# A change to a kernel

A Trainium2 kernel in raw Bass. Each change is traced through the code before it is run; then its result is given, and at the end why.

## The inputs

From the reference program:

~~~python
D_MODEL = 1024
BATCH = 1
SEQ = 512
DEPTH = 2
N_BRANCHES = 4
BRANCH_WIDTH = D_MODEL // 4
HEAD_DIM = 64
N_HEADS = BRANCH_WIDTH // HEAD_DIM
HGRN_CHUNK = 64
IDX_HEADS = 8
IDX_DIM = 32
TOPK_MAX = 256
Q_BLOCK = 128
ROPE_THETA = 10000.0
RWKV_W_LORA = 32
RWKV_A_LORA = 32
RWKV_V_LORA = 32
RWKV_G_LORA = 64
RWKV_COLS = 3 * BRANCH_WIDTH + RWKV_W_LORA + RWKV_A_LORA + RWKV_G_LORA
D_FF = 4 * D_MODEL
NORM_EPS = 1e-6
RWKV_GN_EPS = 64e-5
MASK_VALUE = -1e30
COL_SIZES = (
    BRANCH_WIDTH, BRANCH_WIDTH, BRANCH_WIDTH, BRANCH_WIDTH,
    BRANCH_WIDTH, BRANCH_WIDTH, BRANCH_WIDTH,
    IDX_HEADS * IDX_DIM, IDX_DIM, IDX_HEADS,
    RWKV_COLS,
    BRANCH_WIDTH, BRANCH_WIDTH, BRANCH_WIDTH, N_HEADS,
    N_BRANCHES * D_MODEL,
)
IN_COLS = sum(COL_SIZES)
kernel_name = 'hybrid_gated_hgrn2_dsa_rwkv7_fox'
F32 = jnp.float32
_drawn_inputs = setup_inputs
def setup_inputs(seed: int = 0) -> dict:
    key = jax.random.key(seed)
    ks = jax.random.split(key, 32)
    W = BRANCH_WIDTH
    def nrm(k, shape, scale):
        return scale * jax.random.normal(k, shape, F32)
    def gain(k, n):
        return 1.0 + nrm(k, (DEPTH, n), 0.02)
    return {
        'x': nrm(ks[0], (BATCH, SEQ, D_MODEL), 1.0),
        'norm_mix_pre': gain(ks[1], D_MODEL),
        'norm_mix_post': gain(ks[2], D_MODEL),
        'norm_mlp_pre': gain(ks[3], D_MODEL),
        'norm_mlp_post': gain(ks[4], D_MODEL),
        'w_in': nrm(ks[5], (DEPTH, D_MODEL, IN_COLS), D_MODEL ** -0.5),
        'w_branch': nrm(ks[6], (DEPTH, N_BRANCHES, W, D_MODEL), W ** -0.5),
        'w_out': nrm(ks[7], (DEPTH, D_MODEL, D_MODEL), D_MODEL ** -0.5),
        'hgrn_lb_logits': nrm(ks[8], (DEPTH, W), 1.0),
        'hgrn_norm_w': gain(ks[9], HEAD_DIM),
        'fox_f_bias': 2.0 + nrm(ks[10], (DEPTH, N_HEADS), 0.5),
        'rwkv_mu': jax.random.uniform(ks[11], (DEPTH, RWKV_COLS), F32),
        'rwkv_w0': -3.0 + nrm(ks[12], (DEPTH, W), 1.0),
        'rwkv_w2': nrm(ks[13], (DEPTH, RWKV_W_LORA, W), 0.5 * RWKV_W_LORA ** -0.5),
        'rwkv_a0': nrm(ks[14], (DEPTH, W), 0.5),
        'rwkv_a2': nrm(ks[15], (DEPTH, RWKV_A_LORA, W), RWKV_A_LORA ** -0.5),
        'rwkv_g2': nrm(ks[16], (DEPTH, RWKV_G_LORA, W), RWKV_G_LORA ** -0.5),
        'rwkv_k_k': 0.85 + nrm(ks[17], (DEPTH, W), 0.05),
        'rwkv_k_a': 1.0 + nrm(ks[18], (DEPTH, W), 0.05),
        'rwkv_r_k': nrm(ks[19], (DEPTH, N_HEADS, HEAD_DIM), 0.1),
        'rwkv_ln_w': gain(ks[20], W),
        'rwkv_ln_b': nrm(ks[21], (DEPTH, W), 0.02),
        'rwkv_v0': nrm(ks[22], (DEPTH - 1, W), 0.5),
        'rwkv_v1': nrm(ks[23], (DEPTH - 1, W, RWKV_V_LORA), W ** -0.5),
        'rwkv_v2': nrm(ks[24], (DEPTH - 1, RWKV_V_LORA, W), RWKV_V_LORA ** -0.5),
        'w_up': nrm(ks[25], (DEPTH, D_MODEL, D_FF), D_MODEL ** -0.5),
        'w_down': nrm(ks[26], (DEPTH, D_FF, D_MODEL), D_FF ** -0.5),
    }
def setup_inputs(seed=0):
    import zlib
    import numpy as np
    out = dict(_drawn_inputs(seed))
    spreads = {}
    factors = {'norm_mlp_pre': 2.72,
     'norm_mlp_post': 2.907,
     'hgrn_norm_w': 13.517,
     'rwkv_ln_w': 19.107,
     'rwkv_ln_b': 18.539,
     'norm_mix_post': 2.749,
     'fox_f_bias': 5.521,
     'rwkv_r_k': 4.058}
    for name, (base, spread) in spreads.items():
        noise = np.random.default_rng([zlib.crc32(name.encode()), seed]).standard_normal(out[name].shape)
        drawn = base * np.exp(spread * noise) if base else spread * noise
        out[name] = jnp.asarray(drawn.astype(out[name].dtype))
    for name, factor in factors.items():
        out[name] = (out[name] * factor).astype(out[name].dtype)
    return out
~~~

## The kernel

This version passes the check below. Parts that the changes do not touch are left out, as marked.

~~~python
import numpy as np
import concourse.bass as bass
from concourse import mybir
from contextlib import ExitStack
LAYERS, T, D = 2, 512, 1024
P = 128
KT = D // P
W = D // 4
HD = 64
H = W // HD
NT = T // P
FT = W // P
IH, IDIM, TOPK = 8, 32, min(256, T // 4)
# ... lines 14 to 17 left out
CH = KT * P
CHM = CH + FT * P
SLOTS, AHEAD = 4, 3
# ... lines 21 to 55 left out
CHUNKS = MLP_CHUNK0 + 16 * QUARTERS
# ... lines 57 to 60 left out
SLOT = [(c + sum(CHUNK_OF[k] <= c for k in SKIPPED)) % SLOTS for c in range(CHUNKS + AHEAD + 1)]
# ... lines 62 to 69 left out
def schedule():
    reach, taken, gated = {}, {}, {}
    at = 0
    def place(key, steps, limit):
        nonlocal at
        at = max(at, min(at + steps, END[INDEX[limit]]))
# ... lines 76 to 79 left out
        at = max(at, end)
# ... lines 81 to 83 left out
    for lv in range(8):
# ... lines 85 to 110 left out
        for lv in range(1, 7):
# ... lines 112 to 148 left out
LEVELS = [2 ** i for i in range(7)]
# ... lines 150 to 188 left out
    def at(self, layer, k):
        return self.handle, layer * self.per_layer + k
    def up(self, times=1):
        self.count += times
        return self.handle, 1
def trunk_kernel(nc, x_in, wproj, wmerge, wrest, par_in, con_in, mask_in, rope_in, out):
# ... lines 195 to 197 left out
    MUL, ADD, SUB = ALU.mult, ALU.add, ALU.subtract
    ctx = ExitStack()
    with ctx:
# ... lines 201 to 209 left out
        whi = sb("w_hi", [P, SLOTS, CH], f32r)
        wlo0 = nc.sbuf_base
        wraw = sb("w_raw", [P, SLOTS, CH])
        assert nc.sbuf_base == wlo0 + SLOTS * CH * 4
        wlo = nc.alloc_sbuf_tensor_at("w_lo", [P, SLOTS, CH], f32r, offset=wlo0)
# ... lines 215 to 230 left out
        st = sb("st", [P, FT, HD])
# ... lines 232 to 236 left out
        ps = [ctx.enter_context(nc.psum_tensor(f"bank{i}", [P, 512], f32)) for i in range(8)]
        def S(i, half=None):
            v = slab[:, i, :].rearrange("p (t n) -> p t n", t=FT)
            return v if half is None else v[:, half, :]
        def C(name, lo=0, hi=P, n=P):
            return con[lo:hi, CC[name]:CC[name] + n]
# ... lines 243 to 250 left out
        def halves(ap, n, half):
            return ap.rearrange("p (b two n) -> p b two n", two=2, n=n)[:, :, half, :]
        def packed(ap, n):
            return ap.rearrange("p (b n) -> p b n", n=n)
# ... lines 255 to 283 left out
        w_split = signal("weights_split", CHUNKS)
# ... lines 285 to 309 left out
        a_sc = signal("a_scores_ready", 8 * NT)
        a_sc_used = signal("a_scores_taken", 8 * NT)
# ... lines 312 to 328 left out
        b_ix = signal("b_index_scores_ready", IH * 3)
        b_relu = signal("b_relu_done", IH * 3)
        b_acc = signal("b_index_scores_used", IH * 3)
        b_iwc = signal("b_index_weights_copied", 1)
        at_lg = signal("logits_ready", 32)
        at_mx = signal("logits_masked", 32)
# ... lines 335 to 337 left out
        at_pt = signal("probs_taken", 32)
        at_pv = signal("attention_ready", 2 * NT)
        at_o = signal("attention_taken", 2 * NT)
# ... lines 341 to 363 left out
        c_m = signal("c_pairwise_ready", 6 * NT)
        c_mu = signal("c_pairwise_masked", 6 * NT)
# ... lines 366 to 439 left out
        def _(pe):
# ... lines 441 to 443 left out
            with pe.Fori(0, LAYERS) as L:
# ... lines 445 to 453 left out
                def begin(d):
                    name, i, kind, _ = DENSE[d]
                    c = CHUNK_OF[d]
                    if kind == "br":
                        n = int(name[-1])
                        if i == 0:
                            pe.wait_ge(*(y_ready.at(L, n // 2 + 1) if n % 2 == 0 else at_o.at(L, (n // 2 + 1) * NT)))
                    if kind == "tm" or d == 0:
                        c += i == 0
                    if d == FIRST_OF[CHUNK_OF[d]]:
                        pe.wait_ge(*w_split.at(L, c + 1))
# ... lines 465 to 467 left out
                def dense(place_):
                    for s_ in range(step[0], REACH[place_]):
                        d = sum(e <= s_ for e in END)
                        name, i, kind, _ = DENSE[d]
                        k = s_ - (END[d - 1] if d else 0)
                        c = CHUNK_OF[d]
                        src = u if name in RAW or name == "out" else hn
                        if k == 0:
                            begin(d)
                        if name == "bs":
                            pe.wait_ge(*h_norm.at(L, k + 1))
                        if name == "out" and i == 0:
                            pe.wait_ge(*m_split.at(L, k + 1))
                        o_ = bank(d)
                        if kind == "tm":
                            tt = 2 * i + k // 4
                            pair = SLOT[c - i]
                            for k_ in (2 * (k % 4), 2 * (k % 4) + 1):
                                ins = product3(o_[:, (tt % 2) * W:(tt % 2 + 1) * W].rearrange("p (a n) -> p a n", a=2),
                                               [h[:, k_, tt * P:(tt + 1) * P] for h in src],
                                               [w[:, pair:pair + 2, k_ * P:(k_ + 1) * P] for w in wsp], k_ == 0, k_ == KT - 1)
                        elif kind == "br":
                            ins = product3(o_[:, :], weights(c, i % 4 * FT + k), [v[:, int(name[-1]) % 2, k, :] for v in y],
                                           k == 0, k == FT - 1)
                        else:
                            ins = product3(o_[:, :], weights(c, k), [v[:, k, :] for v in src], k == 0, k == KT - 1)
                        if s_ + 1 == END[d]:
                            ins.then_inc(*dense_done.up())
                    step[0] = REACH[place_]
                def enter():
                    begin(0)
                    begin(1)
                    for k in range(KT):
# ... lines 501 to 506 left out
                        ins = mm(ps[4][:, :], C("ones"), xsq[:, k, :], start=k == 0, stop=k == KT - 1)
                    ins.then_inc(*sumsq.up())
                    step[0] = END[1]
                def norm_total(j, b, first):
                    pe.wait_ge(*added.at(L, (j + 1) // 2 * (KT - 2)))
                    mm(ps[b][:, :], C("ones"), rstd[:, :], start=first, stop=False)
                    pe.wait_ge(*squared.at(L, (j + 1) * KT))
# ... lines 514 to 548 stand in the diff
                        for j in range(i // H + 1):
# ... lines 550 to 559 stand in the diff
                pe.wait_ge(*rstd_done.at(L, 1))
                for tt in range(NT):
                    ins = pe.transpose(ps[7][:, tt * P:(tt + 1) * P], rstd[:, tt * P:(tt + 1) * P], C("ident"))
                ins.then_inc(*rstd_tr.up())
                dense("A")
                pe.wait_ge(*rstd_col.at(L, 1))
                E, k_ = S(5), S(1)
# ... lines 567 to 587 stand in the diff
                    if c == 0:
                        pe.wait_ge(*a_sc_used.at(L, 8 * NT))
                    else:
                        pe.wait_ge(*a_tr_used.at(L, c))
                    for t in range(FT):
                        ins = pe.transpose(ps[4][:, t * P:(t + 1) * P], S(5)[:, t, c * P:(c + 1) * P], C("ident"))
                    ins.then_inc(*a_tr.up())
                    dense(("a_keys", c + 1))
                AT = [slab[:, 16 + c // 2, (c % 2) * T:(c % 2 + 1) * T] for c in range(NT)]
                v_ = slab[:, 4, :].rearrange("p (c n) -> p c n", c=NT)
                kh_ = slab[:, 7, :].rearrange("p (c n) -> p c n", c=NT)
                pe.wait_ge(*act_took.at(L, TAKEN_BY["act"][INDEX[("ai", 1)]]))
                for c in range(NT):
                    pe.wait_ge(*a_st.at(L, c + 1))
# ... lines 602 to 613 stand in the diff
                        ins = mm(ps[6][lo:lo + HD, t * HD:(t + 1) * HD], kh_[:, c, h * HD:(h + 1) * HD],
                                 v_[:, c, h * HD:(h + 1) * HD], start=True, stop=True)
                    ins.then_inc(*a_su.up())
                    dense(("a_chunk", c))
                dense(("a_norm", 0))
                pe.wait_ge(*a_sq.at(L, 2))
                for t in range(FT):
                    mm(ps[4 + t][:, :], C("blk"), S(19, t), start=True, stop=True).then_inc(*a_ss.up())
# ... lines 622 to 628 left out
                for r, (src, t, con_name) in enumerate(((8, 0, "roth"), (8, 1, "roth"), (9, 0, "roth"), (9, 1, "roth"),
# ... lines 630 to 632 left out
                    mm(ps[4 + r % 2][:, :], C(con_name), S(src, t), start=True, stop=True).then_inc(*b_rot.up())
                    dense(("b_rope", r))
                mm(ps[6][:, :], C("rep", 0, IDIM), small[0:IDIM, :], start=True, stop=True).then_inc(*b_rep.up())
                pe.wait_ge(*b_rope.at(L, 5))
# ... lines 637 to 654 stand in the diff
                pe.wait_ge(*at_o.at(L, NT))
                dense("c_start")
                pe.wait_ge(*c_act.at(L, 1))
                pe.wait_ge(*par_loaded.at(L, 32))
                i_ = 0
                for lo, hi in ((0, 32), (32, 64)):
                    for t in range(FT):
                        mm(ps[4 + i_ % 4][:, :], lora[lo:hi, t * P:(t + 1) * P], S(15, 0)[lo:hi, :], start=True, stop=True)\
# ... lines 663 to 675 left out
                for t in range(FT):
                    pe.wait_ge(*c_sq.at(L, t + 1))
                    mm(ps[6 + t][:, :], C("blk"), S(5, t), start=True, stop=True).then_inc(*c_ss.up())
                dense(("c_prep", 2))
                for t in range(FT):
                    pe.wait_ge(*c_vgs.at(L, 2))
                    pe.wait_ge(*c_sq.at(L, 3 + t))
                    mm(ps[4 + t][:, :], C("blk"), S(0, t), start=True, stop=True).then_inc(*c_ss.up())
# ... lines 684 to 686 left out
                for src in (8, 5, 14):
                    for half in range(2):
                        if n_tr >= 4:
                            pe.wait_ge(*c_tru.at(L, n_tr - 3))
                        for cc in range(2):
                            for t in range(FT):
                                ins = pe.transpose(ps[4 + n_tr % 4][:, cc * 256 + t * P:cc * 256 + (t + 1) * P],
                                                   S(src)[:, t, (2 * half + cc) * P:(2 * half + cc + 1) * P], C("ident"))
# ... lines 695 to 697 left out
                RT, AA, KK, BB = S(6), S(7), S(8), S(5)
                tm = [slab[:, i, :].rearrange("p (c n) -> p c n", c=NT) for i in (1, 2, 4)]
# ... lines 700 to 718 stand in the diff
                    for lv in range(1, 7):
                        if lv > 1:
                            pe.wait_ge(*c_xxu.at(L, 11 * c + 2 * (lv - 1)))
                        n = LEVELS[lv]
                        for h in range(H):
                            hs, hh = slice(h * P, (h + 1) * P), slice(h * HD, (h + 1) * HD)
                            ins = mm(packed(ps[4][:, hh], n), LTm[:, hs], halves(X_[:, hs], n, 0), start=True, stop=True)
# ... lines 726 to 729 left out
                        if lv < 6:
                            for h in range(H):
                                hs, hh = slice(h * P, (h + 1) * P), slice(h * HD, (h + 1) * HD)
                                ins = mm(packed(ps[5][:, hh], n), XT_[:, hs], halves(PP[:, hs], n, 0), start=True, stop=True)
                            ins.then_inc(*c_xx.up())
                        for h in range(H):
                            hs, hh = slice(h * P, (h + 1) * P), slice(h * HD, (h + 1) * HD)
                            ins = mm(packed(ps[6][:, hh], n), PP[:, hs], halves(XT_[:, hs], n, 1), start=True, stop=True)
# ... lines 738 to 748 stand in the diff
                    pe.wait_ge(*c_xxu.at(L, 11 * c + 11))
                    for h in range(H):
                        hs = slice(h * HD, (h + 1) * HD)
                        ins = mm(ps[5][:, hs], XT_[:, h * P:(h + 1) * P], R_[:, hs], start=True, stop=True)
                    ins.then_inc(*c_u.up())
                    dense(("c_out", c, 1))
# ... lines 755 to 772 stand in the diff
                pe.wait_ge(*c_st.at(L, NT + 1))
                for t in range(FT):
                    mm(ps[4 + t][:, :], C("blk"), S(3, t), start=True, stop=True).then_inc(*c_mean.up())
                dense(("c_norm", 0))
                for t in range(FT):
# ... lines 778 to 780 left out
                    mm(ps[6 + t][:, :], C("blk"), S(5, t), start=True, stop=True).then_inc(*c_var.up())
# ... lines 782 to 800 left out
                def quarter(q, times, extra=lambda j: None):
                    def unit(j, k, src):
                        return product3(ps[j % 4][:, :], weights(MLP_CHUNK0 + j, k), [v[:, k, :] for v in src], k == 0, k == KT - 1)
                    def ready(j):
                        pe.wait_ge(*w_split.at(L, q * 16 + (MLP_CHUNK0 + j + 1)))
# ... lines 806 to 808 left out
                    for k in range(KT):
                        pe.wait_ge(*h_ready.at(L, KT + k + 1))
                        for j in range(2):
                            ins = unit(j, k, hn)
                            if k == KT - 1:
                                ins.then_inc(*dense_done.up(times))
                    for j in range(2, 16):
# ... lines 816 to 820 left out
                        ins.then_inc(*dense_done.up(times))
                        extra(j)
                def eps_term(j):
                    if j == 10:
                        pe.wait_ge(*xsummed.at(L, KT - 1))
                        mm(ps[4][:, :], C("ones"), xsq[:, 0, :], start=True, stop=True).then_inc(*sumsq.up())
# ... lines 827 to 834 left out
        def _(act):
# ... lines 836 to 853 left out
            with act.Fori(0, LAYERS) as L:
# ... lines 855 to 891 left out
                def take_steps(steps, split_steps=0):
                    while place[0] < MLP0 and END[place[0]] <= steps:
# ... lines 894 to 896 left out
                        if by == "act":
                            act.wait_ge(*dense_done.at(L, d + 1))
                            b_ = ps[(BANK0 + d) % 4][:, :]
# ... lines 900 to 902 left out
                            elif name == "out":
                                if i > 4:
                                    act.wait_ge(*added.at(L, i - 4))
                                fn(tmp[:, i % 4, :] if i else rstd[:, :], b_, ACT.Square).then_inc(*squared.up())
# ... lines 907 to 934 left out
                def attention(which, pt):
                    base = 16 * which
                    def transposed(i):
                        b = i // H
                        act.wait_ge(*at_tr.at(L, base + i + 1))
# ... lines 940 to 957 stand in the diff
                    if b == 0 and which:
                        act.wait_ge(*dense_done.at(L, INDEX[("branch1", KT - 1)] + 1))
                    fn(y[0][:, 1, :, b * P:(b + 1) * P], ps[7][:, b % 2 * 256:b % 2 * 256 + 256].rearrange("p (t n) -> p t n", t=FT),
                       ACT.Copy).then_inc(*y_hi.up())
# ... lines 962 to 984 left out
                E = slab[:, 5, :]
                act.wait_ge(*a_diff.at(L, 1))
                fn(E, E, ACT.Exp).then_inc(*a_exp.up())
                take("A")
                take(("a_level", 0))
                for lv in range(1, 8):
                    if lv > 1:
                        act.wait_ge(*a_diff.at(L, lv))
                        fn(E, E, ACT.Exp).then_inc(*a_exp.up())
# ... lines 994 to 1021 left out
                fn(iw[:, :, :], ps[7][:, :].rearrange("p (t n) -> p t n", t=NT)[:, :, SM_IW:SM_IW + IH], ACT.Copy,
                   scale=1.0 / 16.0).then_inc(*b_iwc.up())
                for r in range(1, 7):
                    take(("b_rope", r))
                n_ix = 0
                for b in range(1, NT):
                    for j in range(IH):
                        n = (b + 1) * P
# ... lines 1030 to 1036 stand in the diff
                attention(0, 0)
                take("C")
                act.wait_ge(*c_mix.at(L, 1))
# ... lines 1040 to 1072 left out
                X_, XT_, R_ = c_halves[4:7]
                for c in range(NT):
                    take(("c_mask", c))
                    for k_ in range(11):
                        act.wait_ge(*c_xx.at(L, 11 * c + k_ + 1))
                        n = LEVELS[k_ // 2 + 1]
                        tgt, bk, side = (X_, 5, 0) if k_ % 2 == 0 and k_ < 10 else (XT_, 6, 1)
                        fn(halves(tgt, n, side), packed(ps[bk][:, 0:256], n), ACT.Copy).then_inc(*c_xxu.up())
# ... lines 1081 to 1108 left out
                fn(s5, s5, ACT.Ln, bias=C("ones", SM_F, SM_F + H, 1)).then_inc(*d_ln.up())
# ... lines 1110 to 1125 left out
                def split_ahead(q, j, times):
                    c = MLP_CHUNK0 + (j + AHEAD) % 16
                    s_ = (j + AHEAD) % SLOTS
                    assert SLOT[c] == s_
                    act.wait_ge(w_arrived[s_], L * (16 * LOADS[s_]) + q * 64 + 16 * (LOADED[c] + 4 * ((j + AHEAD) // 16)))
                    fn(whi[:, s_, :], wraw[:, s_, :], ACT.Copy).then_inc(*w_hi_done.up(times))
                def relu_and_split(q, j, times):
                    split_ahead(q, j, times)
                    if j < 8:
# ... lines 1135 to 1137 left out
                        fn(tmp[:, j % 4, :], ps[j % 4][:, :], ACT.Relu).then_inc(*relu_done.up(times))
# ... lines 1139 to 1152 left out
        def _(pool):
            pool.memset(v1st[:, :, :], 0.0).then_inc(cleared, 1)
            for c in (1, 2):
                pool.wait_ge(w_hi_done.handle, c + 1)
                if c == 2:
                    pool.wait_ge(w_split.handle, 2)
                pool.tensor_tensor(wlo[:, c, :], wraw[:, c, :], whi[:, c, :].bitcast(f32), SUB).then_inc(w_split.handle, 1)
            with pool.Fori(0, LAYERS) as L:
# ... lines 1161 to 1167 stand in the diff
                    if m > 1:
                        pool.wait_ge(*added.at(L, first + m - 1))
                    pool.tensor_tensor(rstd[:, :], rstd[:, :], tmp[:, m % 4, :], ADD).then_inc(*added.up())
# ... lines 1171 to 1180 left out
                pool.wait_ge(*m_split.at(L, KT))
                pool.sem_inc(carrier, 1)
                pool.memset(acc[:, :, :], 0.0).then_inc(*acc0.up())
# ... lines 1184 to 1191 stand in the diff
                for j in range(16):
                    lo_ahead(QUARTERS - 1, j, 1)
# ... lines 1194 to 1200 left out
        def _(dve):
# ... lines 1202 to 1207 left out
            for i in range(4):
                dve.wait_ge(x_loaded[i], 16)
                dve.sem_inc(x_tiles.handle, 2)
                for m in (2 * i, 2 * i + 1):
# ... lines 1212 to 1214 left out
                    if m == 0:
                        dve.wait_ge(w_hi_done.handle, 1)
                        tt(wlo[:, 0, :], wraw[:, 0, :], whi[:, 0, :].bitcast(f32), SUB).then_inc(w_split.handle, 1)
# ... lines 1218 to 1222 left out
            with dve.Fori(0, LAYERS) as L:
# ... lines 1224 to 1229 left out
                def norm_lo(m):
                    dve.wait_ge(*h_norm_hi.at(L, m + 1))
                    tt(hn[1][:, m, :], tmp[:, m % 4, :], hn[0][:, m, :].bitcast(f32), SUB).then_inc(*h_norm.up())
                def residual_enter(j, src, gain, part, split_gain, first):
                    dve.wait_ge(*rstd_done.at(L, j))
                    base = dve_step.count
                    def add(m):
                        dve.wait_ge(*dve_step.at(L, base + m + 1))
                        tt(x[:, m, :], x[:, m, :], src[:, m, :], ADD).then_inc(*x_tiles.up())
                    def lo(m):
# ... lines 1240 to 1253 left out
                def gated(place_):
                    while place[0] < MLP0 and END[place[0]] <= GATED_TO[place_]:
                        d = place[0]
                        name, m, kind, _ = DENSE[d]
                        if kind == "br":
                            n, g_ = int(name[-1]), tmp[:, m % 4, :]
                            dve.wait_ge(*dense_done.at(L, d + 1))
                            dve.wait_ge(*act_took.at(L, TAKEN_BY["act"][INDEX[(f"gate{n}", m)]]))
                            tt(g_ if n else acc[:, m, :], ps[(BANK0 + d) % 4][:, :], g_, MUL).then_inc(*product.up())
                            if n == 3 and m >= 2:
                                split_merged(m - 2)
                        place[0] += 1
# ... lines 1266 to 1270 left out
                def taken_raw(name, i):
                    d = INDEX[(name, i)]
                    b_ = ps[(BANK0 + d) % 4][:, :]
# ... lines 1274 to 1315 left out
                b_, E, q_, k_ = (slab[:, i, :] for i in (2, 5, 0, 1))
                AT = [slab[:, 16 + c // 2, (c % 2) * T:(c % 2 + 1) * T] for c in range(NT)]
# ... lines 1318 to 1384 left out
                dve.wait_ge(*b_iwc.at(L, 1))
                def scores(b):
                    return S(4 + (b - 1) // 2, (b - 1) % 2)[:, 0:(b + 1) * P]
                n_ix = 0
                for b in range(1, NT):
                    n = (b + 1) * P
                    sc = scores(b)
                    for j in range(IH):
                        dve.wait_ge(*b_relu.at(L, n_ix + 1))
# ... lines 1394 to 1421 left out
                def softmax(which, bias):
                    base = 16 * which
                    def out_lo(b):
                        dve.wait_ge(*y_hi.at(L, which * NT + b + 1))
                        tb = slice(b * P, (b + 1) * P)
                        tt(y[1][:, 1, :, tb], ps[7][:, b % 2 * 256:b % 2 * 256 + 256].rearrange("p (t n) -> p t n", t=FT),
                           y[0][:, 1, :, tb].bitcast(f32), SUB).then_inc(*at_o.up())
                    def probs(i):
                        n = (i // H + 1) * P
                        buf = S(6 + i % 4 // 2, i % 2)[:, 0:n]
# ... lines 1432 to 1438 stand in the diff
                        dve.wait_ge(*at_lg.at(L, base + i + 1))
                        if i >= 4:
                            dve.wait_ge(*at_tr.at(L, base + i - 3))
                        carry_wait()
# ... lines 1443 to 1455 stand in the diff
                dve.wait_ge(*act_took.at(L, TAKEN_BY["act"][INDEX[("cl", 0)]]))
                for i, (s_, n_) in ((3, (15, 1)), (1, (13, 2)), (2, (14, 2)), (0, (12, 2))):
                    src = S(s_)[:, 0:n_, :]
                    dd = S(0)[:, 0:n_, :]
                    tt(dd[:, :, 1:T], src[:, :, 0:T - 1], src[:, :, 1:T], SUB)
# ... lines 1461 to 1519 left out
                link(dve.tensor_copy(heads(PPs[1]), over_heads(C("ident"))))
                for c in range(NT):
# ... lines 1522 to 1525 left out
                    dve.tensor_copy(heads(X_), over_heads(C("ident")))
                    link(dve.tensor_copy(heads(XT_), over_heads(C("ident"))))
                    for i in range(6):
                        dve.wait_ge(*c_m.at(L, 6 * c + i + 1))
                        if i < 4:
                            pair = c_pairs[i // 2].rearrange("p (m t two n) -> p m t two n", m=2, two=2, n=P)
# ... lines 1532 to 1550 left out
                        link(dve.tensor_copy(heads(PPs[(lv + 1) % 2]), over_heads(C("ident"))))
# ... lines 1552 to 1618 left out
                for m in range(KT):
                    added_down(QUARTERS - 1, m, 1)
                    if m == 2:
                        dve.wait_ge(*sumsq.at(L, 3))
                        v_ = xsq[:, 1, :]
# ... lines 1624 to 1628 left out
def pack_weights(inputs):
# ... lines 1630 to 1634 left out
    for l in range(LAYERS):
# ... lines 1636 to 1644 left out
        for n in range(4):
            for i in range(KT):
                cs = slice(P * i, P * (i + 1))
# ... lines 1648 to 1694 left out
~~~

## The check

Each version is built for the chip and then run in the instruction-level simulator with its race detector on. The run must end, and the outputs must be finite and agree with the reference within bounds. A version can fail by a data race, a semaphore race, a deadlock, NaN or inf, wrong values, a read of memory that it has not written, or a refusal by the build. The simulator fills memory that was never written with NaN and refuses most reads of bytes that still belong to an earlier tile.

## Change 1, to the kernel above

~~~diff
--- before.py
+++ after.py
@@ -514,35 +514,22 @@
                     mm(ps[b][:, :], C("ones"), tmp[:, (KT - 1) % 4, :], start=False, stop=True).then_inc(*sumsq.up())
                 def attention(which, q, k, v, pt):
                     base = 16 * which
-                    def logits(i):
-                        b, h = divmod(i, H)
-                        lo = (h % 2) * HD
+                    def logits(p):
+                        b, t = divmod(p, FT)
                         n = (b + 1) * P
-                        if i >= 2:
-                            pe.wait_ge(*at_mx.at(L, base + i - 1))
+                        if p:
+                            pe.wait_ge(*at_mx.at(L, base + 2 * p))
                         last = which == 0
-                        ins = mm(ps[4 + i % 2][:, 0:n], q[lo:lo + HD, h // 2, b * P:(b + 1) * P],
-                                 k[lo:lo + HD, h // 2, 0:n], start=True, stop=last)
+                        for side in range(2):
+                            lo = side * HD
+                            ins = mm(ps[4 + side][:, 0:n], q[lo:lo + HD, t, b * P:(b + 1) * P], k[lo:lo + HD, t, 0:n],
+                                     start=True, stop=last)
+                            if last:
+                                ins.then_inc(*at_lg.up())
                         if not last:
-                            ins = mm(ps[4 + i % 2][:, b * P:n], C("ident"), C("cneg"), start=False, stop=True)
-                        ins.then_inc(*at_lg.up())
-                    def outputs(i):
-                        b, h = divmod(i, H)
-                        pe.wait_ge(*at_pt.at(L, base + i + 1))
-                        if h == 0 and (b >= 2 or which):
-                            pe.wait_ge(*at_o.at(L, which * NT + b - 1))
-                        lo, o0 = (h % 2) * HD, b % 2 * 256 + h // 2 * P
-                        for j in range(b + 1):
-                            ins = mm(ps[7][lo:lo + HD, o0:o0 + P], v[:, j, h * HD:(h + 1) * HD],
-                                     S(pt + i % 4 // 2, i % 2)[:, j * P:(j + 1) * P], start=j == 0, stop=j == b)
-                        if h == H - 1:
-                            ins.then_inc(*at_pv.up())
-                    logits(0)
-                    logits(1)
-                    for i in range(16):
-                        if i + 2 < 16:
-                            logits(i + 2)
-                        dense(("bd"[which] + "_att", i, 0))
+                            for side in range(2):
+                                mm(ps[4 + side][:, b * P:n], C("ident"), C("cneg"), start=False, stop=True).then_inc(*at_lg.up())
+                    def transposed(i):
                         pe.wait_ge(*at_p.at(L, base + i + 1))
                         if i:
                             pe.wait_ge(*at_pt.at(L, base + i))
@@ -550,10 +537,32 @@
                             ins = pe.transpose(ps[6][:, j * P:(j + 1) * P], S(6 + i % 4 // 2, i % 2)[:, j * P:(j + 1) * P],
                                                C("ident"))
                         ins.then_inc(*at_tr.up())
-                        if i:
-                            outputs(i - 1)
-                        dense(("bd"[which] + "_att", i, 1))
-                    outputs(15)
+                    def outputs(p):
+                        b, t = divmod(p, FT)
+                        pe.wait_ge(*at_pt.at(L, base + 2 * p + 2))
+                        if t == 0 and (b >= 2 or which):
+                            pe.wait_ge(*at_o.at(L, which * NT + b - 1))
+                        o0 = b % 2 * 256 + t * P
+                        for j in range(b + 1):
+                            for side in range(2):
+                                i, h = 2 * p + side, 2 * t + side
+                                ins = mm(ps[7][side * HD:(side + 1) * HD, o0:o0 + P], v[:, j, h * HD:(h + 1) * HD],
+                                         S(pt + i % 4 // 2, i % 2)[:, j * P:(j + 1) * P], start=j == 0, stop=j == b)
+                        if t == FT - 1:
+                            ins.then_inc(*at_pv.up())
+                    logits(0)
+                    for p in range(8):
+                        if p + 1 < 8:
+                            logits(p + 1)
+                        dense(("bd"[which] + "_att", 2 * p, 0))
+                        transposed(2 * p)
+                        dense(("bd"[which] + "_att", 2 * p, 1))
+                        if p:
+                            outputs(p - 1)
+                        dense(("bd"[which] + "_att", 2 * p + 1, 0))
+                        transposed(2 * p + 1)
+                        dense(("bd"[which] + "_att", 2 * p + 1, 1))
+                    outputs(7)
                 enter()
                 dense("A0")
                 pe.wait_ge(once, ONCE)
@@ -567,21 +576,23 @@
                 for lv in range(8):
                     dense(("a_level", lv))
                     pe.wait_ge(*a_ops.at(L, lv + 1))
-                    for b in range(4):
-                        lo = (b % 2) * HD
+                    for pair in (0, 2):
                         if lv:
-                            pe.wait_ge(*a_sc_used.at(L, (lv - 1) * NT + b + 1))
+                            pe.wait_ge(*a_sc_used.at(L, (lv - 1) * NT + pair + 2))
                         for i in range(4):
-                            c, t = 2 * (b // 2) + i // 2, i % 2
+                            c, t = pair + i // 2, i % 2
                             cs = slice(c * P, (c + 1) * P)
-                            if lv == 0:
-                                ins = mm(ps[4 + b][:, i * P:(i + 1) * P], k_[lo:lo + HD, t, cs], S(0)[lo:lo + HD, t, cs],
-                                         start=True, stop=True)
-                            else:
-                                n = LEVELS[lv - 1]
-                                ins = mm(packed(ps[4 + b][:, i * HD:(i + 1) * HD], n), E[lo:lo + HD, t, cs],
-                                         halves(E[lo:lo + HD, t, cs], n, 1), start=True, stop=True)
-                        ins.then_inc(*a_sc.up())
+                            for b in (pair, pair + 1):
+                                lo = (b % 2) * HD
+                                if lv == 0:
+                                    ins = mm(ps[4 + b][:, i * P:(i + 1) * P], k_[lo:lo + HD, t, cs], S(0)[lo:lo + HD, t, cs],
+                                             start=True, stop=True)
+                                else:
+                                    n = LEVELS[lv - 1]
+                                    ins = mm(packed(ps[4 + b][:, i * HD:(i + 1) * HD], n), E[lo:lo + HD, t, cs],
+                                             halves(E[lo:lo + HD, t, cs], n, 1), start=True, stop=True)
+                                if i == 3:
+                                    ins.then_inc(*a_sc.up())
                 dense(("a_keys", 0))
                 pe.wait_ge(*a_ops.at(L, 9))
                 for c in range(NT):
@@ -602,12 +613,14 @@
                     pe.wait_ge(*a_tr_used.at(L, c + 1))
                     if c:
                         pe.wait_ge(*a_o_used.at(L, c))
-                    for h in range(H):
-                        lo, t = (h % 2) * HD, h // 2
-                        o_ = ps[5][lo:lo + HD, t * P:(t + 1) * P]
-                        at_ = AT[2 * (c // 2) + h % 2][:, (c % 2 * 2 + t) * P:(c % 2 * 2 + t + 1) * P]
-                        mm(o_, v_[:, c, h * HD:(h + 1) * HD], at_, start=True, stop=False)
-                        ins = mm(o_, st[lo:lo + HD, t, :], S(6)[lo:lo + HD, t, c * P:(c + 1) * P], start=False, stop=True)
+                    for t in range(FT):
+                        for h in (2 * t, 2 * t + 1):
+                            lo = (h % 2) * HD
+                            at_ = AT[2 * (c // 2) + h % 2][:, (c % 2 * 2 + t) * P:(c % 2 * 2 + t + 1) * P]
+                            mm(ps[5][lo:lo + HD, t * P:(t + 1) * P], v_[:, c, h * HD:(h + 1) * HD], at_, start=True, stop=False)
+                        for lo in (0, HD):
+                            ins = mm(ps[5][lo:lo + HD, t * P:(t + 1) * P], st[lo:lo + HD, t, :], S(6)[lo:lo + HD, t, c * P:(c + 1) * P],
+                                     start=False, stop=True)
                     ins.then_inc(*a_o.up())
                     for h in range(H):
                         lo, t = (h % 2) * HD, h // 2
@@ -637,18 +650,19 @@
                 mm(ps[4][:, :], C("reprot", 0, IDIM), small[0:IDIM, :], start=True, stop=True).then_inc(*b_rot.up())
                 dense(("b_rope", 6))
                 pe.wait_ge(*b_rope.at(L, 7))
+                pe.wait_ge(*b_iwc.at(L, 1))
                 n_ix = 0
                 for b in range(1, NT):
-                    for j in range(IH):
-                        lo, t = (j % 4) * IDIM, j // 4
-                        if n_ix >= 2:
-                            pe.wait_ge(*b_relu.at(L, n_ix - 1))
-                        mm(ps[4 + n_ix % 2][:, 0:(b + 1) * P], S(11)[lo:lo + IDIM, t, b * P:(b + 1) * P],
-                           S(0, 1)[lo:lo + IDIM, 0:(b + 1) * P], start=True, stop=True).then_inc(*b_ix.up())
-                        n_ix += 1
+                    for t in range(2):
+                        if n_ix:
+                            pe.wait_ge(*b_relu.at(L, n_ix))
+                        for j in range(4):
+                            lo = j * IDIM
+                            mm(ps[4 + j][:, 0:(b + 1) * P], S(11)[lo:lo + IDIM, t, b * P:(b + 1) * P],
+                               S(0, 1)[lo:lo + IDIM, 0:(b + 1) * P], start=True, stop=True).then_inc(*b_ix.up())
+                        n_ix += 4
                         dense(("b_ix", n_ix - 1))
                 pe.wait_ge(*b_relu.at(L, n_ix))
-                pe.wait_ge(*b_iwc.at(L, 1))
                 dense(("b_topk", TOPK // 8 - 1))
                 attention(0, S(8), S(9), slab[:, 10, :].rearrange("p (c n) -> p c n", c=NT), 0)
                 dense("C")
@@ -700,19 +714,20 @@
                 LTm, MTm, RBm, RKm, X_, XT_, R_, *PPs = c_halves
                 for c in range(NT):
                     cs = slice(c * P, (c + 1) * P)
-                    for i, ops in enumerate((((BB, AA), (KK, AA)), ((BB, AA), (KK, AA)), ((BB, RT), (KK, RT)),
-                                             ((BB, RT), (KK, RT)), ((AA, BB),), ((AA, BB),))):
-                        lo = (i % 2) * HD
+                    for i, ops in ((0, ((BB, AA), (KK, AA))), (2, ((BB, RT), (KK, RT))), (4, ((AA, BB),))):
                         if i == 0 and c:
                             pe.wait_ge(*c_yu.at(L, c))
                             pe.wait_ge(*c_st.at(L, c + 1))
                         if i >= 4:
-                            pe.wait_ge(*c_mu.at(L, 6 * c + i - 3))
+                            pe.wait_ge(*c_mu.at(L, 6 * c + 2))
                         for m, (a_, b_) in enumerate(ops):
                             for t in range(FT):
-                                ins = mm(ps[4 + i % 4][:, (m * 2 + t) * P:(m * 2 + t + 1) * P], a_[lo:lo + HD, t, cs],
-                                         b_[lo:lo + HD, t, cs], start=True, stop=True)
-                        ins.then_inc(*c_m.up())
+                                for side in range(2):
+                                    lo = side * HD
+                                    ins = mm(ps[4 + (i + side) % 4][:, (m * 2 + t) * P:(m * 2 + t + 1) * P],
+                                             a_[lo:lo + HD, t, cs], b_[lo:lo + HD, t, cs], start=True, stop=True)
+                                    if m == len(ops) - 1 and t == FT - 1:
+                                        ins.then_inc(*c_m.up())
                     dense(("c_mask", c))
                     pe.wait_ge(*c_mu.at(L, 6 * c + 6))
                     pe.wait_ge(*c_x1.at(L, c + 1))
@@ -738,11 +753,15 @@
                         ins.then_inc(*c_xx.up())
                         dense(("c_level", c, lv, 1))
                     pe.wait_ge(*c_st.at(L, c + 1))
-                    for h in range(H):
-                        lo, t, hs = (h % 2) * HD, h // 2, slice(h * HD, (h + 1) * HD)
-                        o_ = ps[7 if h % 2 == 0 else 4][:, t * HD:(t + 1) * HD]
-                        mm(o_, AA[lo:lo + HD, t, cs], st[lo:lo + HD, t, :], start=True, stop=False)
-                        ins = mm(o_, MTm[:, h * P:(h + 1) * P], tm[2][:, c, hs], start=False, stop=True)
+                    for t in range(FT):
+                        for side in range(2):
+                            lo = side * HD
+                            mm(ps[7 if side == 0 else 4][:, t * HD:(t + 1) * HD], AA[lo:lo + HD, t, cs], st[lo:lo + HD, t, :],
+                               start=True, stop=False)
+                        for side in range(2):
+                            h = 2 * t + side
+                            ins = mm(ps[7 if side == 0 else 4][:, t * HD:(t + 1) * HD], MTm[:, h * P:(h + 1) * P],
+                                     tm[2][:, c, h * HD:(h + 1) * HD], start=False, stop=True)
                     ins.then_inc(*c_b.up())
                     dense(("c_out", c, 0))
                     pe.wait_ge(*c_bu.at(L, c + 1))
@@ -755,18 +774,25 @@
                     pe.wait_ge(*c_uu.at(L, c + 1))
                     pe.sem_inc(carrier, 1)
                     U_ = R_[:, 256:512]
-                    for h in range(H):
-                        lo, t, hs = (h % 2) * HD, h // 2, slice(h * HD, (h + 1) * HD)
-                        o_ = ps[6][lo:lo + HD, t * P:(t + 1) * P]
-                        mm(o_, st[lo:lo + HD, t, :], RT[lo:lo + HD, t, cs], start=True, stop=False)
-                        mm(o_, U_[:, hs], RBm[:, h * P:(h + 1) * P], start=False, stop=False)
-                        ins = mm(o_, tm[2][:, c, hs], RKm[:, h * P:(h + 1) * P], start=False, stop=True)
+                    def pair(t):
+                        for side in range(2):
+                            h = 2 * t + side
+                            yield slice(side * HD, side * HD + HD), slice(h * HD, (h + 1) * HD), slice(h * P, (h + 1) * P)
+                    for t in range(FT):
+                        ts_ = slice(t * P, (t + 1) * P)
+                        for ls, hs, hp in pair(t):
+                            mm(ps[6][ls, ts_], st[ls, t, :], RT[ls, t, cs], start=True, stop=False)
+                        for ls, hs, hp in pair(t):
+                            mm(ps[6][ls, ts_], U_[:, hs], RBm[:, hp], start=False, stop=False)
+                        for ls, hs, hp in pair(t):
+                            ins = mm(ps[6][ls, ts_], tm[2][:, c, hs], RKm[:, hp], start=False, stop=True)
                     ins.then_inc(*c_y.up())
-                    for h in range(H):
-                        lo, t, hs = (h % 2) * HD, h // 2, slice(h * HD, (h + 1) * HD)
-                        o_ = ps[7][lo:lo + HD, t * HD:(t + 1) * HD]
-                        mm(o_, tm[1][:, c, hs], U_[:, hs], start=True, stop=False)
-                        ins = mm(o_, tm[0][:, c, hs], tm[2][:, c, hs], start=False, stop=True)
+                    for t in range(FT):
+                        ts_ = slice(t * HD, (t + 1) * HD)
+                        for ls, hs, hp in pair(t):
+                            mm(ps[7][ls, ts_], tm[1][:, c, hs], U_[:, hs], start=True, stop=False)
+                        for ls, hs, hp in pair(t):
+                            ins = mm(ps[7][ls, ts_], tm[0][:, c, hs], tm[2][:, c, hs], start=False, stop=True)
                     ins.then_inc(*c_s.up())
                     dense(("c_out", c, 2))
                 pe.wait_ge(*c_yu.at(L, NT))
@@ -940,18 +966,22 @@
                         fn(S(pt + i % 4 // 2, i % 2)[:, 0:(b + 1) * P], ps[6][:, 0:(b + 1) * P], ACT.Copy)\
                             .then_inc(*at_pt.up())
                         take(("bd"[which] + "_att", i, 1))
-                    for i in range(16):
-                        b, h = divmod(i, H)
-                        n = (b + 1) * P
+                    def exps(i):
+                        n = (i // H + 1) * P
                         buf = S(6 + i % 4 // 2, i % 2)
                         act.wait_ge(*at_mx.at(L, base + i + 1))
                         fn(buf[:, 0:n], buf[:, 0:n], ACT.Exp, scale=-1.0, bias=col[:, 1, i % 4:i % 4 + 1],
                            accum_out=col[:, 2, i % 4:i % 4 + 1]).then_inc(*at_ex.up())
-                        if i:
-                            transposed(i - 1)
-                        if i % H == 1 and i > 1:
-                            attn_out(which, i // H - 1)
-                    transposed(15)
+                    exps(0)
+                    exps(1)
+                    for p in range(8):
+                        transposed(2 * p)
+                        if p + 1 < 8:
+                            exps(2 * p + 2)
+                            exps(2 * p + 3)
+                        transposed(2 * p + 1)
+                        if p % FT == 0 and p:
+                            attn_out(which, p // FT - 1)
                     attn_out(which, NT - 1)
                 def attn_out(which, b):
                     act.wait_ge(*at_pv.at(L, which * NT + b + 1))
@@ -1030,7 +1060,7 @@
                         act.wait_ge(*b_ix.at(L, n_ix + 1))
                         if n_ix >= 2:
                             act.wait_ge(*b_acc.at(L, n_ix - 1))
-                        fn(S(3, n_ix % 2)[:, 0:n], ps[4 + n_ix % 2][:, 0:n], ACT.Relu).then_inc(*b_relu.up())
+                        fn(S(3, n_ix % 2)[:, 0:n], ps[4 + j % 4][:, 0:n], ACT.Relu).then_inc(*b_relu.up())
                         n_ix += 1
                         take(("b_ix", n_ix - 1))
                 take(("b_topk", TOPK // 8 - 1))
@@ -1161,7 +1191,10 @@
                 def lo_part(c):
                     pool.wait_ge(*w_hi_done.at(L, c + 1))
                     s_ = SLOT[c]
-                    pool.tensor_tensor(wlo[:, s_, :], wraw[:, s_, :], whi[:, s_, :].bitcast(f32), SUB).then_inc(*w_split.up())
+                    for n in range(4):
+                        cs = slice(n * W, (n + 1) * W)
+                        ins = pool.tensor_tensor(wlo[:, s_, cs], wraw[:, s_, cs], whi[:, s_, cs].bitcast(f32), SUB)
+                    ins.then_inc(*w_split.up())
                 def add_square(j, m):
                     first = j // 2 * (KT - 2)
                     pool.wait_ge(*squared.at(L, j * KT + m + 1))
@@ -1184,8 +1217,10 @@
                 def lo_ahead(q, j, times):
                     s_ = (j + AHEAD) % SLOTS
                     pool.wait_ge(*w_hi_done.at(L, q * 16 + (MLP_CHUNK0 + j + AHEAD + 1)))
-                    pool.tensor_tensor(wlo[:, s_, :], wraw[:, s_, :], whi[:, s_, :].bitcast(f32), SUB)\
-                        .then_inc(*w_split.up(times))
+                    for n in range(4):
+                        cs = slice(n * W, (n + 1) * W)
+                        ins = pool.tensor_tensor(wlo[:, s_, cs], wraw[:, s_, cs], whi[:, s_, cs].bitcast(f32), SUB)
+                    ins.then_inc(*w_split.up(times))
                 with pool.Fori(0, QUARTERS - 1) as q:
                     for j in range(16):
                         lo_ahead(q, j, QUARTERS - 1)
@@ -1432,7 +1467,7 @@
                         dve.wait_ge(*at_ex.at(L, base + i + 1))
                         link(dve.reciprocal(col[:, 6, i % 4:i % 4 + 1], col[:, 2, i % 4:i % 4 + 1]))
                         ts(buf, buf, col[:, 6, i % 4:i % 4 + 1], None, MUL).then_inc(*at_p.up())
-                    for i in range(16):
+                    def masked(i):
                         b, h = divmod(i, H)
                         n = (b + 1) * P
                         buf = S(6 + i % 4 // 2, i % 2)[:, 0:n]
@@ -1443,13 +1478,18 @@
                         dve.tensor_tensor_reduce(out=buf, in0=ps[4 + i % 2][:, 0:n], in1=bias(b, h, n), scale=-HD ** -0.5,
                                                  scalar=3e38, op0=ADD, op1=ALU.min, accum_out=col[:, 1, i % 4:i % 4 + 1])\
                             .then_inc(*at_mx.up())
-                        if i:
-                            probs(i - 1)
-                            gated(("bd"[which] + "_att", i - 1, 1))
-                        if i % H == 1 and i > 1:
-                            out_lo(i // H - 1)
-                    probs(15)
-                    gated(("bd"[which] + "_att", 15, 1))
+                    masked(0)
+                    masked(1)
+                    for p in range(8):
+                        for i in (2 * p, 2 * p + 1):
+                            probs(i)
+                        if p + 1 < 8:
+                            masked(2 * p + 2)
+                            masked(2 * p + 3)
+                        for i in (2 * p, 2 * p + 1):
+                            gated(("bd"[which] + "_att", i, 1))
+                        if p % FT == 1 and p > 1:
+                            out_lo(p // FT - 1)
                     out_lo(NT - 1)
                 softmax(0, lambda b, h, n: C("cneg") if b == 0 else scores(b))
                 gated("C")
~~~

### Trace

1. The hunks in order.
 - PE `attention`: logits are issued per head pair into `ps[4]`/`ps[5]`. Transposes stay single, and outputs are per pair in `ps[7]`. Semaphores: `at_lg`, `at_mx`, `at_p`, `at_pt`, `at_tr`, `at_o`, `at_pv`.
 - A levels: bank pairs (4,5) and (6,7) are interleaved, with one `a_sc_used` wait per pair.
 - A chunk output: the four heads are regrouped per `t` in `ps[5]`.
 - Index scores: banks 4 to 7, one `b_relu` wait per four heads, `b_iwc` wait moved up, `dense` called once per four.
 - C pairwise, `c_b`, `c_y`, `c_s`: matmuls interleaved by side in banks 4 to 7.
 - ACT: `exps` runs two ahead, `attn_out` is moved, and relu reads `ps[4 + j % 4]`.
 - Pool: the subtraction is cut into four 256-column pieces.
 - DVE: `masked` and `probs` are paired, `gated` and `out_lo` moved.

2. Logits banks. `logits(p)` waits `at_mx >= base + 2p`, so masks 2p-2 and 2p-1, the last readers of `ps[4]` and `ps[5]`, are done. p=1 waits base+2, p=7 waits base+14. Head i=2p+side gives b=i//4 and h=2t+side, and `masked(i)` reads `ps[4 + i % 2]`, the same bank. For `which`=0 the two increments follow side order. For `which`=1 each bank gets its first matmul, then the `cneg` matmul carrying the increment. The sides occupy different banks, so their flags do not interact.

3. First trips of the protocol. PE `logits(0)` gives `at_lg`=2; DVE masks 0 and 1; ACT runs `exps(0)`, `exps(1)`; DVE runs `probs(0)`, `probs(1)`. PE `logits(1)` needs `at_mx` 2 and has it. PE `transposed(0)` needs `at_p` 1. ACT copies 0, then `exps(2)` needs `at_mx` 3 from `masked(2)`, which needs `at_lg` 3, already issued. PE `transposed(1)` needs `at_pt` 1, given before those exps. No cycle.

4. Middle trip, p=3. DVE `masked(8)` needs `at_lg` 9 from `logits(4)`, at the head of PE trip 3, and `at_tr` 5. `masked(9)` needs `at_tr` 6, from PE trip 2. ACT `exps(8)` and `exps(9)` follow `transposed(6)`. PE `outputs(2)` needs `at_pt` 6, from ACT trip 2. At p=7, no logits or exps remain; `outputs(6)` waits `at_pt` 14 and `outputs(7)` waits 16.

5. Can `out_lo` come too late for `outputs`? DVE calls it at p=3, 5, 7 for blocks 0, 1, 2. PE `outputs(4)`, issued in trip 5, waits `at_o` 1; `outputs(6)`, in trip 7, waits 2. ACT `attn_out` runs at p=2, 4, 6 and needs `at_pv` from `outputs(1)`, `(3)`, `(5)`, issued in PE trips 2, 4, 6. Each producer comes no later than its consumer. For `which`=1, `outputs(0)` waits 3 and `outputs(2)` waits 4, both satisfied by the first softmax.

6. Buffer reuse. `masked(i)` overwrites the buffer of i-4 after `at_tr >= base+i-3`, so the transpose reading it has finished. The attention rotates through four columns of `col`: `exps(2p+2)` rewrites the sum read by `probs(2p-2)`, one DVE trip before the mask it waits on. For the probability copies, ACT writes 2p+4 after `at_tr` 2p+5. PE issues that transpose in trip p+2, after `outputs(p)` in trip p+1, and matmuls complete in program order. Closed.

7. Does the later `gated` hold a dense bank PE needs? DVE reaches `gated` for 2p after `masked(2p+3)`, which needs `logits(p+1)`, at the head of PE trip p, and, from p=1, `at_tr` 2p from PE trip p-1. The `take` for 2p+1 on ACT sits behind `exps(2p+3)`, which needs the same mask, issued before `gated`, and behind the `at_tr` wait in `transposed(2p+1)`. The circle does not close on the printed order; the schedule tables and the bank waits inside `begin` are left out.

8. `ps[7]` in attention. Sides write partitions 0-63 and 64-127, so interleaved j accumulations sit in different quadrants. Within a quadrant, t=0 completes before t=1 starts.

9. A levels. The pair wait is `(lv-1)*4 + pair + 2`: 2 and 4 for lv=1, 26 and 28 for lv=7. It covers both banks of the pair. Formerly c was `2*(b//2)+i//2`, which equals `pair + i//2`. Increments come at i=3 in order b, b+1, so `a_sc` counts mean the same heads. Lower and upper rows go to different banks.

10. A chunk. Both full-row matmuls start, then `st[0:64]` and `st[64:128]` accumulate into opposite partition halves of `ps[5]`. Do two row tiles in one bank conflict? The Trainium skill (PSUM) measures the TensorE collision for different row tiles in one bank × quadrant; here the quadrants are 0-1 against 2-3. The same page quotes a vendor sentence barring different row tiles from one bank at the same time without that limit, so a residual doubt stays. `c_y` has the same shape in `ps[6]`.

11. Index scores. Group t=0 writes banks 4-7 with rows 0, 32, 64, 96; ACT reads `4 + j % 4`, matching. The next group waits `b_relu` 4, 8, up to 20, and the final wait is 24. Is `ps[7]` still holding `iw`? The moved `pe.wait_ge(*b_iwc.at(L, 1))` precedes the first write. `ps[6]` held the replicated key that feeds the rotated key, and PE waits `b_rope` 7 before reading; the reader's own lines are left out.

12. `dense` is now called at 3, 7, ..., 23 while ACT still calls `take(("b_ix", 0))`. PE issues the four index matmuls unblocked, then `dense(("b_ix", 3))`, which covers all four takes. ACT never needs a later relu for them, so neither side starves.

13. C pairwise. i=0 uses banks 4,5; i=2 uses 6,7; i=4 gives `(4+side)%4` = 0,1, banks 4,5, after `c_mu >= 6c+2`. Increments total six, in order 1 to 6. `c_b` keeps sides in banks 7 and 4, each accumulation closing before t=1 starts there. `c_y` runs start, middle, stop per side in separate partition halves; `c_s` matches in `ps[7]`. The generator `pair` is defined after the A loop's integer is last used, and the `pair` in `dense` is local.

14. Pool. W=256 and CH=1024, so four slices cover 0 to 1024. `wlo` aliases `wraw` at the same addresses, and each piece reads and writes only its own columns. Each Q7 core works its own partitions through the instructions in turn, so the last increment follows the earlier pieces on each core. The instruction completes only when all eight are done and the writes have drained. The `w_split` counts do not change.

15. Weighing. No count mismatch, circular wait or uncovered overwrite follows from the printed lines. The riskiest new access is the index matmul into `ps[7]`, closed by the moved `b_iwc` wait. Next come the adjacent row tiles in `ps[5]` and `ps[6]`, closed by their separate quadrants. The hidden dense schedule leaves a small chance of deadlock. The forecast is that the version should pass.

Verdict before the run: it passes the check (chance of passing: 83 in 100).

### Result

The version failed with a data race.

~~~text
PsumBankConflict: PSUM bank conflict (core 0): PE WRITE(bank7) and the earlier Activation READ(bank7) both use PSUM bank 7, partitions 0-31, and nothing orders them: the earlier instruction is Activation instruction #166 and engine PE is only synchronized with Activation instructions through #165.
Prior Instruction I-9355 : ACT Activation wait:S[attention_ready]>=R[Activation_tmp_9352] out=[dt.float32r@y_hi_set+1024:[[2048, 128], [512, 2], [1, 128]]] in=[dt.float32@bank7_set:[[512, 128], [1, 256]], 0, 1, 0] func=ActivationFunctionType.Copy  update:S[attention_hi_ready]++1
Current Instruction I-3632 :  PE Matmult wait:S[probs_taken]>=R[PE_tmp_3629] out=[dt.float32@bank7_set+256:[[512, 64], [1, 128]]] in=[dt.float32@slab_set:[[20480, 128], [1, 128]], dt.float32@slab_set+10240:[[20480, 128], [1, 64]]] start_tensor_calc=True stop_tensor_calc=False tile_size=(128, 64) tile_position=(0, 0) 
~~~

## Trying a fix

The Activation read is `attn_out(0, 0)`: `ps[7]` columns 0 to 255, copied to `y[0]`. The PE write at `bank7_set+256` is `outputs(2)`, block 1, t=0. Different columns still share a bank and quadrant. For `which`=0 and b=1, `outputs` has no `at_o` wait. Its `at_pt` 6 comes from `transposed(5)`, which ACT runs just before `attn_out(0, 0)`. Formerly `out_lo(0)` preceded `probs(5)` on DVE, so PE's `at_p` 6 wait ordered both `ps[7]` reads before block 1. Change 1 moved `out_lo(0)` to the end of DVE trip 3, after `probs(6)`. The order must return for every block. Calling `out_lo` at the end of trips 2, 4 and 6 supplies it; an `at_o` wait alone could deadlock behind `gated` in trip 3.

~~~diff
--- before.py
+++ after.py
@@ -1489,5 +1489,5 @@
                         for i in (2 * p, 2 * p + 1):
                             gated(("bd"[which] + "_att", i, 1))
-                        if p % FT == 1 and p > 1:
+                        if p % FT == 0 and p:
                             out_lo(p // FT - 1)
                     out_lo(NT - 1)
~~~

PE waits `at_p` 7, 11 and 15 in `transposed` before `outputs(2)`, `outputs(4)` and `outputs(6)`. Each count now follows `out_lo` for the preceding block, which itself waits `y_hi`, so both readers of bank 7 are covered. `out_lo(0)` needs `attn_out(0)`, fed by `outputs(1)` in PE trip 2, and no later probability, so no circle shows. Counts stay equal. The left-out dense schedule and faults in later branches remain the risk. Chance of passing: 84 in 100.

The patched version passed the check.

The pass confirms that the restored order closes the reported conflict; the patched version was not run on a chip. This is a cure: `out_lo` in trips 2, 4 and 6 holds back the next `probs`, and so PE's `at_p` wait, until both reads are done. It gives up letting that `probs` run ahead of the block's copy. The deadlock feared from an `at_o` wait alone rests on the left-out dense schedule and was not run.

## Why change 1 failed

Rule (the Trainium skill, PSUM, and the message): accesses by two engines to one bank × quadrant must be ordered, whatever the columns. Before the change no direct wait did this for block 1 of the first attention; the chain from `y_hi` through DVE to `at_p` did. A chip would be exposed too: overlap raises `PSUM_COLLISION`, and the read can return wrong data. Whether the timings would meet there was not run.

The trace in hindsight. Step 5 stopped short, though its printed counts hold. It asked "Can `out_lo` come too late for `outputs`?" as a deadlock question and closed on "Each producer comes no later than its consumer". It did not ask whether the `at_o` waits also guard bank 7 as a whole. They guard the reused column half: `outputs(4)`, waiting for 1, does not cover block 1's readers, which share the bank. Step 8 checked `ps[7]` only among matmuls.

Step 4 already had `at_pt` 6 from ACT trip 2; `attn_out` printed below `transposed(2 * p + 1)` showed that this wait alone does not cover the read.

Step 15 looked for an "uncovered overwrite". The write and the read use different columns, so nothing is overwritten, but the accesses to one bank were unordered and the forecast of a pass was false. Its list of the riskiest accesses also left out the attention outputs in `ps[7]`. The patched version leaves the wait counts of steps 4 and 5 as they are and moves only the place of `out_lo`.

To carry over. When accesses to a shared PSUM bank are moved in a software pipeline, check every two accesses by different engines to the same bank × quadrant, in any columns, reads and writes alike, and recheck orders that held only through another semaphore's chain.
